# A change to a kernel

A Trainium2 kernel in raw Bass. Each change is traced through the code before it is run; then its result is given, and at the end why.

## The inputs

From the reference program:

~~~python
D_MODEL = 1024
BATCH = 1
SEQ = 256
DEPTH = 2
GRID_W = 64
CTX_LEN = 256
N_HEADS = 8
N_KV_HEADS = 2
HEAD_DIM = 128
Q_PER_KV = N_HEADS // N_KV_HEADS
ROPE_THETA = 10000.0
Q_BLOCK = 128
GLA_HEADS = 4
GLA_DK = D_MODEL // 2 // GLA_HEADS
GLA_DV = D_MODEL // GLA_HEADS
GLA_RANK = 16
GLA_TAU = 16.0
GLA_CHUNK = 64
CONV_CH = D_MODEL
CONV_WIDTH = 31
D_FF = -(-8 * D_MODEL // (3 * 256)) * 256
ALPHA = (2.0 * DEPTH) ** 0.25
BETA = (8.0 * DEPTH) ** -0.25
NORM_EPS = 1e-6
ATT_Q = N_HEADS * HEAD_DIM
ATT_KV = N_KV_HEADS * HEAD_DIM
GLA_K = GLA_HEADS * GLA_DK
GLA_V = GLA_HEADS * GLA_DV
N_BRANCH = 3
MEM_SPLITS = (ATT_KV, ATT_KV, GLA_K, GLA_V, 2 * GLA_RANK)
REST_SPLITS = (ATT_Q, GLA_K, GLA_V, 2 * CONV_CH, N_BRANCH * D_MODEL)
MEM_COLS = sum(MEM_SPLITS)
IN_COLS = MEM_COLS + sum(REST_SPLITS)
HEAD_DIM_2 = 64
FOX_HEADS = 4
NSA_HEADS = 8
NSA_KV_GROUPS = 2
DIL_HEADS = 4
MIX_WIDTH = (FOX_HEADS + NSA_HEADS + DIL_HEADS) * HEAD_DIM_2
ROPE_THETA_2 = 500000.0
def setup_inputs(seed=0):
    out = dict(first_inputs(seed))
    for name, value in second_inputs(seed + 1).items():
        if name != "x":
            out[name + "_2"] = value
    return out
def setup_inputs(seed=0):
    import zlib
    import numpy as np
    out = dict(_drawn_inputs(seed))
    spreads = {}
    factors = {'ctx': 3.836,
     'c_ctx': 3.323,
     'b_ada': 3.673,
     'q_norm': 39.428,
     'k_norm': 42.207,
     'gla_w_a2': 8.0,
     'gla_b_a': 5.391,
     'gla_norm': 60.843,
     'conv_b_dw': 8.0,
     'conv_ln_g': 31.841,
     'conv_ln_b': 28.435,
     'b_nsa_gate_2': 8.0,
     'cmp_pos_k_2': 4.086,
     'conv_b_2': 4.732}
    for name, (base, spread) in spreads.items():
        noise = np.random.default_rng([zlib.crc32(name.encode()), seed]).standard_normal(out[name].shape)
        drawn = base * np.exp(spread * noise) if base else spread * noise
        out[name] = jnp.asarray(drawn.astype(out[name].dtype))
    for name, factor in factors.items():
        out[name] = (out[name] * factor).astype(out[name].dtype)
    return out
~~~

## The kernel

This version passes the check below. Parts that the changes do not touch are left out, as marked.

~~~python
from contextlib import ExitStack
import numpy as np
import concourse.bass as bass
from concourse import mybir
ALU = mybir.AluOpType
ACT = mybir.ActivationFunctionType
AXX = mybir.AxisListType.X
F32 = mybir.dt.float32
F32R = mybir.dt.float32r
BF16 = mybir.dt.bfloat16
I32 = mybir.dt.int32
P = 128
DEPTH = 2
# ... lines 14 to 16 left out
NFF = 22
# ... lines 18 to 36 left out
    def up(self, *label):
        self.n += self.step
        self.at[label] = self.n
        return self.sem, self.step
    def also(self, *label):
        self.at[label] = self.n
    def to(self, *label):
        return self.sem, (self.at[label] if self.final else self.at.get(label, 1))
# ... lines 45 to 47 left out
    def wait_ge(self, sem, value):
        if self.reached.get(sem, 0) < value:
            self.reached[sem] = value
            self.engine.wait_ge(sem, value)
# ... lines 52 to 57 left out
def bc(ap, axis, n):
    a = ap.unsqueeze(axis)
    shape = list(a.shape)
    shape[axis] = n
    return a.to_broadcast(shape)
# ... lines 63 to 73 left out
def program(nc, A, out):
    with ExitStack() as ctx:
# ... lines 76 to 82 left out
        XT = sb("XT", [P, 8, 512])
        HT, at_ht = placed("HT", [P, 8, 512])
# ... lines 85 to 88 left out
        CM = sb("CM", [P, 8, P])
        Z, at_z = placed("Z", [P, 7168])
        CG = Z[:, 0:5120]
        LGX = Z[:, 5120:7168].rearrange("p (k n) -> p k n", k=4)
        RINGL = over("RINGL", [P, NSLOT, 1024], at_ring)
        HTR = over("HTR", [P, 8, 512], at_ht)
# ... lines 95 to 101 left out
        ARR = over("ARR", [P, 20480], at_ar)
        ROPE = sb("ROPE", [P, 2, 256])
# ... lines 104 to 107 left out
        SM = sb("SM", [P, 320])
        ROWS = sb("ROWS", [P, 1024])
        SCP = sb("SCP", [P, 8, 32])
        RS, at_rs = placed("RS", [P, 3, 512])
        RSR = over("RSR", [P, 3, 512], at_rs)
        banks = [ctx.enter_context(nc.psum_tensor(f"PS{i}", [P, 512], F32))[:, :] for i in range(8)]
        ONES, M1024, M256, M128, IDENT, R1, R2, _ = (CM[:, i, :] for i in range(8))
        EPS_COL = COL[:, NCOL:NCOL + 1]
        XA, CA, BOTH = slice(0, 256), slice(256, 512), slice(0, 512)
        X = XA
# ... lines 118 to 120 left out
        def col(name, l, i=0):
            c = COL_AT[name, l] + i
            return COL[:, c:c + 1]
        def view(a, n, m, src=None):
            return (AR if src is None else src)[:, a:a + n * m].rearrange("p (k n) -> p k n", k=n)
# ... lines 126 to 134 left out
        p_block, p_ada, p_norm, p_gla, p_att, p_mix = (
            signal(n) for n in ("pe_block", "pe_ada", "pe_norm", "pe_gla", "pe_att", "pe_mix"))
        a_upper, a_ada, a_norm, a_gla, a_att, a_merge, a_ffn, a_mix = (
            signal(n) for n in ("act_upper", "act_ada", "act_norm", "act_gla", "act_att", "act_merge", "act_ffn",
                                "act_mix"))
        d_ada, d_norm, d_gla, d_att, d_conv, d_merge, d_ffn, d_mix = (
            signal(n) for n in ("dve_ada", "dve_norm", "dve_gla", "dve_att", "dve_conv", "dve_merge", "dve_ffn",
                                "dve_mix"))
        g_lower, g_ht, g_norm = signal("pool_lower"), signal("pool_ht"), signal("pool_norm")
        RINGS = {"WH0": WH0, "WH1": WH1, "WH2": WH2}
        blocks, phases, splits = [], [], []
        bank_of, stage_block = {}, {}
        def ps(*label):
            return banks[bank_of.get(label, 0)]
        FOLD2 = COL[:, NCOL + 2:NCOL + 4]
        ROW = [ROWS[:, 0:512], ROWS[:, 512:1024]]
        MEAN, RSTD = RS[:, 0, 0:128], RS[:, 0, 128:256]
# ... lines 152 to 162 left out
        ATB = [view(19456 + 512 * i, 2, 256) for i in range(2)]
# ... lines 164 to 182 left out
        SQ = [AR[:, 17408 + 512 * i:17920 + 512 * i] for i in range(6)]
        MXC, NMC, DEN, REC = (SM[:, 64 + 16 * i:80 + 16 * i] for i in range(4))
# ... lines 185 to 190 left out
        HN = (of(HTH2), of(HTR))
# ... lines 192 to 205 left out
        QK = view(0, 16, 256)
        VX = AR[:, 4096:5632].rearrange("p (t h n) -> p t h n", t=2, h=6)
# ... lines 208 to 217 left out
        GQ = AR[:, 15360:15408].rearrange("p (t n) -> p t n", t=2)
# ... lines 219 to 224 left out
        BNG = CG[:, 416:464].rearrange("p (l n) -> p l n", l=2)
# ... lines 226 to 228 left out
        BFG = CG[:, 2400:2408].rearrange("p (l h) -> p l h", l=2)
# ... lines 230 to 232 left out
        LFT = SM[:, 272:296].rearrange("p (a t h) -> p a t h", a=3, t=2)
        MX, NMX, DN, RC = (SM[:, 32 + 48 * i:80 + 48 * i].rearrange("p (u q) -> p u q", q=2) for i in range(4))
        CM_ = [SM[:, 224 + 16 * i:240 + 16 * i].rearrange("p (u q) -> p u q", q=2) for i in range(3)]
        F2 = view(12288, 8, 256)
        FFV = view(0, NFF, 256)
        MP2 = (of(ZR, 5120, 256), of(ARR, 10240, 256))
        FP2 = (of(ARR, 5632, 256), of(ARR, 0, 256))
# ... lines 240 to 245 left out
        ROTATED = {4, 5, 6, 7, 8, 9, 10, 12, 13, 14, 15}
        FIRST_TILES = (0, 2, 1, 3)
        TILE_AT = dict(enumerate((12, 14, 13, 15, 10, 4, 8, 11, 5, 6, 7, 9)))
        MIX_AT = {14: 0, 17: 1, 20: 2, 23: 3}
        MIX_ROWS = (0, 1, 6, 7)
        WINDOWS_AT, COMPRESS_AT, SCORES_AT, TURNED_AT = 9, 15, 16, 18
        HIDDEN_AT = {10: (0, 0), 11: (0, 1), 12: (1, 0), 13: (1, 1)}
        FOLD_AT = {12: 0, 14: 1}
# ... lines 254 to 261 stand in the diff
            return (*nid, k) if p else (*nid, k, "x")
        def gla_heads(l):
            return [(l, seq, h) for seq in ((1, 0) if l == 0 else (0,)) for h in range(4)]
# ... lines 265 to 268 left out
        def tensor(e):
# ... lines 270 to 275 left out
            def take(*label, until):
                i = turn[0] % in_turn[0]
                turn[0] += 1
                return bank(i, *label, until=until)
# ... lines 280 to 285 left out
            def mm(out_, lhsT, rhs, start, stop):
                return e.matmul(out_, lhsT, rhs, start=start, stop=stop)
# ... lines 288 to 308 left out
            def project(name, l, ct, src, ready, cols, until, kt_total=8, order=range(8)):
                n_cols = cols.stop - cols.start
                o = take(name, l, ct, until=until)[:, 0:n_cols]
                hi, lo = src
                for k0 in range(0, kt_total, 8):
                    k = min(8, kt_total - k0)
                    n, up, low = load(A[name][l, ct, :, k0 * P:(k0 + k) * P], k * P)
                    for i, j in enumerate(order[0:k]):
                        kt = k0 + j
                        pe.wait_ge(*ready(kt))
                        w = slice(j * P, j * P + P)
                        mm(o, up[:, w], hi(kt, cols), k0 + i == 0, False)
                        mm(o, up[:, w], lo(kt, cols), False, False)
                        last = mm(o, low[:, w], hi(kt, cols), False, k0 + i == kt_total - 1)
# ... lines 323 to 329 stand in the diff
                    o = take(name, l, ct, until=until)[:, 0:cols.stop - cols.start]
                    work.append((name, ct, o, *load(A[name][l, ct, :, 0:1024], 1024, lower=False)))
                for k in range(8):
                    pe.wait_ge(*ready(k))
# ... lines 334 to 339 stand in the diff
                        t = mm(o, low[:, k * P:k * P + P], hi(k, cols), False, k == 7)
                    t.then_inc(*p_block.up(n))
                    p_block.also(name, l, ct)
                    stage_block[name, l, ct] = n
            def project_tok(name, l, g, tiles, width, per, src, ready, until, after=lambda q: None):
                os_ = [take(name, l, g, t, until=until(t)) for t in tiles]
                hi, lo = src
                for q in range(8 // per):
                    n, up, low = load(A[name][l, g * (8 // per) + q, :, 0:per * width], per * width)
                    pe.wait_ge(*ready(per * q + per - 1))
                    for o, t in zip(os_, tiles):
                        o, x = o[:, 0:width], slice(t * P, t * P + P)
                        for j in range(per):
                            kt, w = per * q + j, slice(j * width, (j + 1) * width)
                            mm(o, hi(kt, x), up[:, w], kt == 0, False)
                            mm(o, lo(kt, x), up[:, w], False, False)
                            last = mm(o, hi(kt, x), low[:, w], False, kt == 7)
                    last.then_inc(*p_block.up(n))
                    after(q)
                p_block.also(name, l, g)
                stage_block[name, l, g] = n
# ... lines 361 to 389 left out
            def in_strips(o, src, start, stop):
                w = src.shape[-1] // 4
                for j in range(4):
                    t = mm(o[32 * j:32 * j + 32, 0:w], M1024[:, 0:32], src[:, w * j:w * j + w], start, stop)
                return t
            def out_of_strips(o, row, n):
                w = n // 4
                for j in range(4):
                    t = mm(o[:, w * j:w * j + w], IDENT[:, 32 * j:32 * j + 1].to_broadcast([P, P]), row[:, 0:w],
                           True, True)
                return t
            def layernorm(nid, src, ready, cols):
# ... lines 402 to 484 left out
                        o = take("sums", *heads[n], tile, until=(a_gla, "sums", *heads[n], tile))
# ... lines 486 to 490 left out
                        t.then_inc(*p_gla.up("sums", *heads[n], tile))
# ... lines 492 to 592 left out
                    out_of_strips(o, RSA[i % 4], n).then_inc(*p_att.up("scale", l, i))
# ... lines 594 to 678 left out
            for l in range(DEPTH):
                last = l == DEPTH - 1
# ... lines 681 to 688 left out
                halves = [("w_glu", i % 2 * 8 + i // 2, (a_merge if i % 2 else d_merge, "glu", l, i // 2))
# ... lines 690 to 724 left out
                layernorm(("p", l, 1), XT, lambda k: pe.wait_ge(*d_merge.to("res", l, "w_out", k)), cols)
                layernorm(("m", l, 2), XT, lambda k: pe.wait_ge(*a_norm.to("post", l, 1, k)), cols)
# ... lines 727 to 729 left out
                for j in range(1, NFF):
                    if j > 1:
                        project("w_ff_gate", l, j, HB, h3, cols, (a_ffn, "gate", l, j))
                    project("w_ff_up", l, j, HB, h3, cols, (d_ffn, "ff", l, j))
                    if j % 4 == 3:
                        fill(1)
                for ct in range(8):
                    residual(l, "w_ff_down", ct, FP, lambda k: d_ffn.to("lo", l, k), NFF)
                layernorm(("p", l, 2), XT, lambda k: pe.wait_ge(*d_merge.to("res", l, "w_ff_down", k)), cols)
                if not last:
# ... lines 740 to 757 stand in the diff
                        o = take("forget", l, until=(a_mix, "ct8", l))
                        pe.wait_ge(*d_mix.to("lf", l))
                        mm(o[0:4, 0:128], LFT[:, 2, 0, :], TRI, True, True)
# ... lines 761 to 767 stand in the diff
                mm(o, R2, QK[:, i, :], True, True).then_inc(*p_mix.up("rot", l, i))
            def mix_rows(l, n):
                kt = MIX_ROWS[n]
                if n == 0:
                    for i in range(4):
                        bank(3 + i, "w_mix", l, i, until=(a_mix, "fsq", l, "w_mix", i))
# ... lines 774 to 780 left out
                t.then_inc(*p_block.up(b))
# ... lines 782 to 840 left out
            def compressed(l):
# ... lines 842 to 844 left out
                halves = o[:, 0:256].rearrange("p (u two n) -> p two u n", two=2, n=16)
# ... lines 846 to 860 left out
            def attention2(l, h):
                def weigh(u):
# ... lines 863 to 869 left out
                    if kind == "fox":
                        pe.wait_ge(*a_mix.to("ct8", l))
                        one = IDENT[0:4, u:u + 1].to_broadcast([4, P])
# ... lines 873 to 923 left out
            def mix_out(l, name, src, ready, kt_total, at):
# ... lines 925 to 927 left out
                for ct in range(9):
                    if ct < 8:
                        project(name, l, ct, src, ready, X, (a_mix, "fsq", l, name, ct), kt_total)
                    if ct:
                        pe.wait_ge(*a_mix.to("fsq", l, name, ct - 1))
                        t = in_strips(bm, sq[:, ct - 1, :], ct == 1, ct == 8)
                t.then_inc(*p_mix.up("ms", l, name))
                mix_scale(l, name)
# ... lines 936 to 950 stand in the diff
        def scalar(e):
            act = Waits(e)
            up_at, up_end = [0], [0]
            ada_at = [0, 0, 0]
            def uppers(n):
                while up_at[0] < min(n + 1, up_end[0]):
                    b = up_at[0]
                    up_at[0] += 1
                    _, width, name, j, before = blocks[b]
                    if name is None:
                        continue
                    act.wait_ge(*block_in[b % NSLOT].to(b))
                    if before is not None:
                        act.wait_ge(*p_block.to(before))
                    e.activation(RINGS[name][:, j, 0:width], RING[:, b % NSLOT, 0:width], ACT.Copy).then_inc(
                        *a_upper.up(b))
# ... lines 967 to 970 left out
            def ahead(*label):
                b = stage_block[label]
                rounded = [s for s in splits if b < s <= b + NSLOT - 1]
                uppers(max([b] + rounded[:2]))
            def product(*label):
                ahead(*label)
                act.wait_ge(*p_block.to(*label))
            def copy(out_, in_, f=ACT.Copy, bias=0.0, scale=1.0):
                return e.activation(out_, in_, f, bias=bias, scale=scale)
# ... lines 980 to 997 left out
            def layernorm(nid, dst, cols, done, then=None):
                n = cols.stop - cols.start
                act.wait_ge(*p_norm.to("means", *nid))
                act.wait_ge(*done)
                copy(MEAN[:, 0:n // 4], ps("means", *nid)[:, 0:n // 4]).then_inc(*a_norm.up("mean", *nid))
                fill(1)
                for h in range(4):
                    ks = slice(2 * h, 2 * h + 2)
                    act.wait_ge(*d_norm.to("sub", *nid, h))
                    copy(SQN[:, ks, 0:n], dst[:, ks, cols], ACT.Square).then_inc(*a_norm.up("sq", *nid, h))
                fill(1)
                act.wait_ge(*p_norm.to("var", *nid))
                root(RSTD[:, 0:n // 4], ps("var", *nid)[:, 0:n // 4], done).then_inc(*a_norm.up("sd", *nid))
                if then is not None:
                    then()
            def modulate(nid, cols, shift, scale, upper, done, then):
# ... lines 1014 to 1020 left out
                act.wait_ge(*d_ada.to("one", 12 * l + 2 * scale + 1))
# ... lines 1022 to 1024 left out
            def modulate_tile(nid, p, c, k, shift, scale, upper):
                l = nid[1]
                if c.stop == CA.stop:
                    act.wait_ge(*d_norm.to("mul", *part(nid, k, p)))
                    copy(HT[:, k, CA], HT[:, k, CA], ACT.Identity, MOD[:, l, 8 * shift + k, 1:2],
                         MOD[:, l, 8 * scale + k, 1:2]).then_inc(*a_norm.up("aff", *nid, k))
                    act.wait_ge(*a_norm.to("aff", *nid, k))
                if c.start == XA.start:
                    act.wait_ge(*d_norm.to("aff", *nid, k))
                copy(upper(k, c), HT[:, k, c]).then_inc(*a_norm.up("hi", *part(nid, k, p)))
            def post(l, i, cols, done, then=None):
# ... lines 1036 to 1045 stand in the diff
            def post_tile(l, i, k, cols):
                act.wait_ge(*d_norm.to("mul", "p", l, i, k))
                copy(XT[:, k, cols], XT[:, k, cols], ACT.Identity, col(f"ln{i}_b", l, k),
                     col(f"ln{i}_g", l, k)).then_inc(*a_norm.up("post", l, i, k))
            def gla_gates(l, seq, tile):
# ... lines 1051 to 1059 left out
                for d in range(2):
                    act.wait_ge(*a_gla.to("abs", l, seq, tile, d))
                    copy(G2[d], G2[d], ACT.Exp, scale=-1.0).then_inc(*a_gla.up("gexp", l, seq, tile, d))
# ... lines 1063 to 1116 left out
                            copy(XE[:, 4 * i:4 * i + 4, :], ps("sums", *heads[n], i).rearrange("p (k n) -> p k n", k=4),
                                 ACT.Exp, scale=1.0 / 16).then_inc(*a_gla.up("sums", *heads[n], i))
# ... lines 1119 to 1160 left out
            def att_projections(l):
                items = att_items(l)
                def raw(i):
                    name, ct, dst, cols, _ = items[i]
                    product(name, l, ct)
                    copy(dst, ps(name, l, ct)[:, 0:cols.stop]).then_inc(*a_att.up("raw", l, i))
# ... lines 1167 to 1189 left out
            def attend(l, who, q0, nk):
                n = nk * P
                def weigh(u):
# ... lines 1193 to 1196 left out
                    e.activation(SQ[u % 5][:, 0:n], ps("score", l, who, u)[:, 0:n], ACT.Exp, bias=NMC[:, c],
                                 scale=SCALE1, accum_out=DEN[:, c]).then_inc(*a_att.up("exp", l, who, u))
# ... lines 1199 to 1323 left out
            for l in range(DEPTH):
                last = l == DEPTH - 1
# ... lines 1326 to 1366 left out
                modulate(("m", l, 2), cols, 3, 4, HB[0], d_norm.to("mul", "p", l, 1, 7),
                         lambda: uppers(stage_block["w_ff_gate", l, 1]))
                ffn(l)
                residual(l, "w_ff_down", 5)
                if last:
                    post(l, 2, cols, d_norm.to("mul", "m", l, 2, 7), lambda: phase(4))
                else:
# ... lines 1374 to 1387 stand in the diff
                root(RSTD[:, 0:64], ps("rms", *nid)[:, 0:64],
# ... lines 1389 to 1411 stand in the diff
                copy(LFT[:, 1], LFT[:, 1], ACT.Exp, scale=-1.0).then_inc(*a_mix.up("lf2", l))
                act.wait_ge(*a_mix.to("lf2", l))
                copy(LFT[:, 1], LFT[:, 1], ACT.Ln, bias=1.0).then_inc(*a_mix.up("lf3", l))
                for i in FIRST_TILES:
                    tile2(l, i)
                    if i == 1:
                        act.wait_ge(*p_mix.to("forget", l))
# ... lines 1419 to 1425 stand in the diff
            def compress_hidden(l, a):
                act.wait_ge(*p_mix.to("hid", l, a))
                copy(HID[:, a], ps("hid", l, a)[:, 0:64].rearrange("p (j n) -> p j n", j=2)[:, :, 0:30],
# ... lines 1429 to 1437 left out
            def compressed(l):
                flat = PC.rearrange("p u q n -> p (u q) n")
                act.wait_ge(*d_mix.to("pcs", l))
                copy(flat, flat, ACT.Exp, scale=SCALE2).then_inc(*a_mix.up("pce", l))
# ... lines 1442 to 1446 left out
            def attention2(l):
                def weigh(u):
# ... lines 1449 to 1451 left out
                    for qt, w in HALVES:
                        t = e.activation(PQ[u % 4][:, w], ps("w2", l, u)[:, w], ACT.Exp, bias=NMX[:, u, qt:qt + 1],
                                         scale=SCALE2, accum_out=DN[:, u, qt:qt + 1])
# ... lines 1455 to 1498 left out
            def mix_out(l, name, at):
                sq = view(at, 8, 256)
                if name == "w_mix":
                    for i in range(4):
# ... lines 1503 to 1505 left out
                        copy(sq[:, 2 * i:2 * i + 2, :], b, ACT.Square).then_inc(*a_mix.up("fsq", l, name, i))
                else:
                    for ct in range(8):
                        product(name, l, ct)
                        b = ps(name, l, ct)[:, 0:256]
                        copy(F2[:, ct, :], b)
# ... lines 1512 to 1521 stand in the diff
                    copy(conv_tile(j), ps("w_up", l, j)[:, 0:256], ACT.Identity, col("conv_b_2", l, j),
                         CVW[:, 88 + j:89 + j]).then_inc(*a_ffn.up("conv", l, j))
                for j in range(NFF + 1):
                    if j < NFF:
                        one(j)
                        one(j + NFF)
                        act.wait_ge(*d_ffn.to("conv", l, j))
                        copy(conv_tile(j), conv_tile(j), ACT.Silu).then_inc(*a_ffn.up("silu", l, j))
                    if j:
# ... lines 1531 to 1541 stand in the diff
            return TB[(j // NFF + 2 * (j % NFF)) % 4][:, 0:256]
        def vector(e):
            dve = Waits(e)
            ada_at = [0, 0, 0]
            def tt(out_, a, b, op):
                return e.tensor_tensor(out_, a, b, op)
# ... lines 1548 to 1551 left out
            def stt(out_, a, s, b, op0, op1):
                return e.scalar_tensor_tensor(out=out_, in0=a, scalar=s, in1=b, op0=op0, op1=op1)
            def ada_mod(a):
# ... lines 1555 to 1558 left out
                tt(m, ps("ada_turn", a)[:, 0:8].rearrange("p (c n) -> p c n", n=2), bc(COL[:, c:c + 4], 2, 2),
                   ALU.add).then_inc(*d_ada.up("mod", a))
                if g // 2 in (1, 4):
                    dve.wait_ge(*d_ada.to("mod", a))
                    ts(m, m, 1.0, None, ALU.add).then_inc(*d_ada.up("one", a))
# ... lines 1564 to 1574 left out
            def layernorm(nid, src, dst, cols, then=lambda p, c, k: None):
# ... lines 1576 to 1592 left out
            def lowers(nid, full, upper, lower, cols, order=range(8)):
                for k in order:
                    dve.wait_ge(*a_norm.to("hi", *nid, k))
                    tt(lower(k, cols), full[:, k, cols], upper(k, cols), ALU.subtract).then_inc(
                        *d_norm.up("lo", *nid, k))
# ... lines 1598 to 1627 left out
            def gla_outputs(l, side):
# ... lines 1629 to 1677 left out
                def grams(u):
# ... lines 1679 to 1681 left out
                    dst = ATB[n % 2][:, tile, tile * P:tile * P + P]
# ... lines 1683 to 1685 left out
                    for i in range(7):
                        src = (b1 if i < 4 else b2)[:, (i % 4) * P:(i % 4) * P + P]
# ... lines 1688 to 1805 left out
            def glu(l, side):
                n = cols_of(l).stop
                for ct in range(8):
                    first = l == 0 and ct == 5
# ... lines 1810 to 1921 left out
            def tables():
# ... lines 1923 to 1937 left out
                for n, shift in ((1, 0.0), (0, 0.25)):
# ... lines 1939 to 1946 left out
                    step(stt(r, k, -c1, ang, ALU.mult, ALU.add))
                    yield True
                    step(stt(r, k, -c2, r, ALU.mult, ALU.add))
                    yield True
                    step(stt(r, k, -c3, r, ALU.mult, ALU.add))
                    yield True
                    step(ts(r, r, float(2.0 * np.pi * shift), 3.1415925, ALU.add, ALU.min))
# ... lines 1954 to 1959 stand in the diff
            dve.wait_ge(*x_in.to("all"))
            for l in range(DEPTH):
                last = l == DEPTH - 1
# ... lines 1963 to 1966 left out
                e.memset(GLRT[32:33, :], 1.0).then_inc(*d_gla.up("one", l))
# ... lines 1968 to 1993 left out
                if not last:
                    ada_at[:] = 12, 12, 24
                layernorm(("p", l, 1), XT, XT, cols)
# ... lines 1997 to 2035 stand in the diff
                        src = QK[64 * g:64 * g + 64, tile, :]
                        e.tensor_copy(TK[0:64, a, g, :], src)
                        t = e.tensor_copy(TK[64:128, a, g, 0:255], src[:, 1:256])
# ... lines 2039 to 2048 left out
            def compressed(l):
                m, d, r = CM_
                for par in range(2):
                    src = ps("cscore", l)[:, 0:256].rearrange("p (u q two n) -> p two u q n", u=4, q=2, two=2)[:, par, :, :, 0:15]
                    pc = PC.rearrange("p (u two) q n -> p two u q n", two=2)[:, par]
                    dve.wait_ge(*p_mix.to("cscore", l))
                    e.tensor_copy(pc, src).then_inc(*d_mix.up("pc", l, par))
# ... lines 2056 to 2077 left out
            def attention2(l):
# ... lines 2079 to 2086 left out
                def scale(u):
# ... lines 2088 to 2111 left out
                def values(u):
                    kind, par, q, k, v, o_, br, _ = UNITS[u]
                    if par and kind == "sel":
# ... lines 2115 to 2117 left out
                        tt(MIX[64:128, o_, :], MIX[64:128, o_, :], b[64:128, 256:512], ALU.add).then_inc(
                            *d_mix.up("mix", l, u))
                def lower(u):
                    kind, par, q, k, v, o_, br, _ = UNITS[u]
                    if par and kind != "win":
                        dve.wait_ge(*a_mix.to("mp", l, o_))
                        tt(MP2[1](o_, X), MIX[:, o_, :], MP2[0](o_, X), ALU.subtract).then_inc(*d_mix.up("mp", l, o_))
                for i in range(ROUNDS2 + 1):
                    if i < 24:
# ... lines 2127 to 2134 stand in the diff
                        compressed(l)
                    if 0 <= i - 3 < 24:
                        turn_over(i - 3)
                    if 0 <= i - 4 < 24:
                        values(i - 4)
                    if 0 <= i - 5 < 24:
                        lower(i - 5)
            def mix_out(l, name, norm):
                r = RSTD[:, 0:64]
                dve.wait_ge(*a_mix.to("sd", l, name))
# ... lines 2145 to 2160 stand in the diff
                        *d_ffn.up("tap1", l, j))
# ... lines 2162 to 2186 stand in the diff
            pool = Waits(e)
            low_at = [0]
            def lowers(n):
                while low_at[0] < n:
                    b = low_at[0]
                    low_at[0] += 1
                    _, width, name, j, _ = blocks[b]
                    if name is None:
                        continue
                    pool.wait_ge(*a_upper.to(b))
                    i = b % NSLOT
                    e.tensor_tensor(RINGL[:, i, 0:width], RING[:, i, 0:width], RINGS[name][:, j, 0:width],
                                    ALU.subtract).then_inc(*g_lower.up(b))
            def norm_lower(nid, p, c, k, upper, lower):
# ... lines 2201 to 2211 stand in the diff
                parts = norm_parts(("m", l, 1), BOTH)
                for k in range(8):
                    norm_lower(("m", l, 1), *parts[0], k, *HA)
                if l:
                    for k in range(8):
                        lowers(stage_block["w_glu", l, 0] + min(2 * k + 5, 16))
                        norm_lower(("m", l, 1), *parts[1], k, *HA)
                lowers(stage_block["gla", l])
                pool.wait_ge(*p_block.to("w_qg", l, 3))
                for k in range(8):
                    t = e.tensor_tensor(HT[:, k, :], ARR[:, 512 * k:512 * k + 512], HTR[:, k, :], ALU.add)
                t.then_inc(*g_ht.up(l))
# ... lines 2224 to 2234 stand in the diff
            load_at = [0]
            def loads(n):
                while load_at[0] < n:
# ... lines 2238 to 2240 left out
                    if b >= NSLOT:
                        sp.wait_ge(*p_block.to(b - NSLOT))
# ... lines 2243 to 2245 left out
            e.dma_start(SM[:, 0:16], A["cc"]).then_inc(*const_in.up("all"))
            e.dma_start(XT[:, :, 0:256], A["x"]).then_inc(*x_in.up("x"))
            e.dma_start(XT[:, :, 256:512], A["ctx"]).then_inc(*x_in.up("all"))
# ... lines 2249 to 2254 left out
            e.dma_start(ROPE[:, :, :], A["rope1"]).then_inc(*rope_in.up("all"))
# ... lines 2256 to 2395 left out
    cut = lambda lo, n: w[:, :, lo:lo + n]
# ... lines 2397 to 2461 left out
~~~

## The check

Each version is built for the chip and then run in the instruction-level simulator with its race detector on. The run must end, and the outputs must be finite and agree with the reference within bounds. A version can fail by a data race, a semaphore race, a deadlock, NaN or inf, wrong values, a read of memory that it has not written, or a refusal by the build. The simulator fills memory that was never written with NaN and refuses most reads of bytes that still belong to an earlier tile.

## Change 1, to the kernel above

~~~diff
--- before.py
+++ after.py
@@ -254,8 +254,10 @@
         ROUNDS2 = 28
         def mix_bank(u):
             return 7 if u >= 12 else 6 + UNITS[u][5] % 2
+        RR, ROPER = RS[:, 1, 0:256], RS[:, 2, :].rearrange("p (s n) -> p s n", s=2)
+        RCOL = SM[:, 300:302]
         def qk_ready(i):
-            return (d_mix, "rot") if i in ROTATED else (a_mix, "raw")
+            return (d_mix, "rot" if i in ROTATED else "raw")
         def norm_parts(nid, cols):
             return ((0, XA), (1, CA)) if nid == ("m", 1, 1) else ((1, cols),)
         def part(nid, k, p):
@@ -323,7 +325,7 @@
                     last.then_inc(*p_block.up(n))
                 p_block.also(name, l, ct)
                 stage_block[name, l, ct] = n
-            def group(l, items, src, ready, cols):
+            def group(l, items, src, ready, cols, after=lambda k: None):
                 hi, lo = src
                 work = []
                 for name, ct, until in items:
@@ -334,6 +336,7 @@
                     for name, ct, o, n, up, low in work:
                         mm(o, up[:, k * P:k * P + P], hi(k, cols), k == 0, False)
                         mm(o, up[:, k * P:k * P + P], lo(k, cols), False, False)
+                    after(k)
                 for name, ct, o, n, up, low in work:
                     pe.wait_ge(*g_lower.to(n))
                     for k in range(8):
@@ -740,18 +743,32 @@
                     fill_all()
                     ring("WH0")
                     layernorm(("m", l + 1, 1), XT, lambda k: pe.wait_ge(*a_norm.to("post", l, 2, k)), BOTH)
-            def normed(nid, ready):
-                o = take("rms", *nid, until=(a_norm, "rsd", *nid))
-                for k in range(8):
-                    pe.wait_ge(*a_norm.to("rsq", *nid, k))
-                    t = in_strips(o, view({1: 14336, 2: 18432}[nid[1]], 8, 256)[:, k, :], k == 0, k == 7)
-                t.then_inc(*p_norm.up("rms", *nid))
-                o = take("rrstd", *nid, until=(d_norm, "nmul", *nid, 7))
+            def normed(nid, k):
+                if k == 0:
+                    take("rms", *nid, until=(a_norm, "rsd", *nid))
+                pe.wait_ge(*a_norm.to("rsq", *nid, k))
+                t = in_strips(ps("rms", *nid), view({1: 14336, 2: 18432}[nid[1]], 8, 256)[:, k, :], k == 0, k == 7)
+                if k == 7:
+                    t.then_inc(*p_norm.up("rms", *nid))
+            def normed_out(nid):
+                o = take("rrstd", *nid, until=(d_norm, "rr", *nid))
                 pe.wait_ge(*d_norm.to("rrstd", *nid))
-                out_of_strips(o, RSTD, 256).then_inc(*p_norm.up("rrstd", *nid))
+                t = out_of_strips(o, RSTD, 256)
+                if nid[1] == 1:
+                    for q in range(4):
+                        r = 64 * (q % 2)
+                        t = mm(o[r:r + 64, 256 + q // 2:257 + q // 2], RSTD[:, 0:64], IDENT[:, 32 * q:32 * q + 1],
+                               True, True)
+                t.then_inc(*p_norm.up("rrstd", *nid))
             def projections2(l, h):
-                project_tok("w_t1", l, 0, range(2), 284, 2, HN, h, lambda t: (d_mix, "t1", l, t))
-                project_tok("w_t0", l, 0, range(2), 512, 2, HN, h, lambda t: (a_mix, "t0", l, t))
+                def sums(q):
+                    normed((l, 1), 2 * q)
+                    normed((l, 1), 2 * q + 1)
+                def factors(q):
+                    if q == 0:
+                        normed_out((l, 1))
+                project_tok("w_t1", l, 0, range(2), 284, 2, HN, h, lambda t: (d_mix, "t1", l, t), sums)
+                project_tok("w_t0", l, 0, range(2), 512, 2, HN, h, lambda t: (a_mix, "t0", l, t), factors)
                 for i in FIRST_TILES:
                     tile2(l, i, h)
                     if i == 1:
@@ -761,7 +778,7 @@
                         mm(o[0:4, 128:256], LFT[:, 2, 0, :], ONES, True, False)
                         mm(o[0:4, 128:256], LFT[:, 2, 1, :], TRI, False, True).then_inc(*p_mix.up("forget", l))
             def tile2(l, i, h):
-                project("w_in2", l, i, HN, h, X, (a_mix, "raw", l, i))
+                project("w_in2", l, i, HN, h, X, (a_mix if i in ROTATED else d_mix, "raw", l, i))
             def rotate2(l, i):
                 o = take("rot2", l, i, until=(d_mix, "rots", l, i))[:, 0:256]
                 pe.wait_ge(*a_mix.to("raw", l, i))
@@ -936,15 +953,14 @@
             in_turn[0] = 8
             ring("WH2")
             for l in range(DEPTH):
-                normed((l, 1), None)
-                projections2(l, lambda k: g_norm.to("nlo", l, 1, k))
-                attention2(l, lambda k: g_norm.to("nlo", l, 1, k))
+                projections2(l, lambda k: d_norm.to("nlo", l, 1, k))
+                attention2(l, lambda k: d_norm.to("nlo", l, 1, k))
                 mix_rest(l)
-                normed((l, 2), None)
-                h = lambda k: g_norm.to("nlo", l, 2, k)
+                h = lambda k: d_norm.to("nlo", l, 2, k)
                 halves = [("w_up", i % 2 * NFF + i // 2, (d_ffn, "conv", l, i % 2 * NFF + i // 2))
                           for i in range(2 * NFF)]
-                group(l, halves[0:3], HN, h, X)
+                group(l, halves[0:3], HN, h, X, lambda k: normed((l, 2), k))
+                normed_out((l, 2))
                 for name, ct, until in halves[3:]:
                     project(name, l, ct, HN, h, X, until)
                 mix_out(l, "w_down", FP2, lambda k: d_ffn.to("lo2", l, k), NFF, 14336)
@@ -1036,10 +1052,6 @@
                 nid = ("p", l, i)
                 layernorm(nid, XT, cols, done, then)
                 if nid == ("p", 1, 2):
-                    for k in range(8):
-                        act.wait_ge(*d_norm.to("mul", *nid, k))
-                        copy(view(14336, 8, 256)[:, k, :], XT[:, k, X], ACT.Square, col("ln2_b", 1, k),
-                             col("ln2_g", 1, k)).then_inc(*a_norm.up("rsq", 0, 1, k))
                     return
                 for k in range(8):
                     post_tile(l, i, k, cols)
@@ -1374,14 +1386,17 @@
                     post(l, 2, cols, d_norm.to("mul", "m", l, 2, 7))
                     fill_all()
                     modulate(("m", 1, 1), BOTH, 0, 1, HA[0], d_norm.to("mul", "p", 0, 2, 7), lambda: phase(2))
-            def normed(nid, then):
+            def normed(nid, name, then):
                 l, i = nid
-                first = nid == (0, 1)
-                if first:
-                    post_tile(1, 2, 0, X)
-                    post_tile(1, 2, 1, X)
-                for k in range(0 if first else 8):
-                    act.wait_ge(*d_mix.to("xt", *((l - 1, "w_down") if i == 1 else (l, "w_mix")), k))
+                then()
+                for k in range(8):
+                    if nid == (0, 1):
+                        post_tile(1, 2, k, X)
+                        act.wait_ge(*a_norm.to("post", 1, 2, k))
+                    else:
+                        act.wait_ge(*d_mix.to("xt", *((l - 1, "w_down") if i == 1 else (l, "w_mix")), k))
+                    copy(HN[0](k, X), XT[:, k, X], ACT.Identity, scale=col(name, l, k)).then_inc(
+                        *a_norm.up("nhi", *nid, k))
                     copy(view({1: 14336, 2: 18432}[i], 8, 256)[:, k, :], XT[:, k, X], ACT.Square).then_inc(
                         *a_norm.up("rsq", *nid, k))
                 act.wait_ge(*p_norm.to("rms", *nid))
@@ -1389,23 +1404,18 @@
                      d_norm.to("mul", "p", 1, 2, 7) if nid == (0, 1) else
                      d_mix.to("xt", *((l - 1, "w_down") if i == 1 else (l, "w_mix")), 7)).then_inc(
                              *a_norm.up("rsd", *nid))
-                then()
-                for k in range(2 if first else 8, 8):
-                    post_tile(1, 2, k, X)
-                for k in range(8):
-                    act.wait_ge(*d_norm.to("nmul", *nid, k))
-                    copy(HN[0](k, X), HT[:, k, X]).then_inc(*a_norm.up("nhi", *nid, k))
             def projections2(l):
                 product("w_t1", l, 0)
+                act.wait_ge(*d_norm.to("rr", l, 1))
                 for t in range(2):
-                    copy(VX[:, t, 4:6, :], ps("w_t1", l, 0, t)[:, 0:256].rearrange("p (h n) -> p h n", h=2)).then_inc(
-                        *a_mix.up("v1", l, t))
+                    copy(VX[:, t, 4:6, :], ps("w_t1", l, 0, t)[:, 0:256].rearrange("p (h n) -> p h n", h=2),
+                         ACT.Identity, scale=RCOL[:, t:t + 1]).then_inc(*a_mix.up("v1", l, t))
                     act.wait_ge(*d_mix.to("t1", l, t))
                     copy(GQ[:, t, :], GQ[:, t, :], ACT.Sigmoid).then_inc(*a_mix.up("gq", l, t))
                 product("w_t0", l, 0)
                 for t in range(2):
-                    copy(VX[:, t, 0:4, :], ps("w_t0", l, 0, t).rearrange("p (h n) -> p h n", h=4)).then_inc(
-                        *a_mix.up("t0", l, t))
+                    copy(VX[:, t, 0:4, :], ps("w_t0", l, 0, t).rearrange("p (h n) -> p h n", h=4),
+                         ACT.Identity, scale=RCOL[:, t:t + 1]).then_inc(*a_mix.up("t0", l, t))
                 act.wait_ge(*d_mix.to("t1", l, 1))
                 copy(LFT[:, 1], LFT[:, 0], ACT.Abs).then_inc(*a_mix.up("lf1", l))
                 act.wait_ge(*a_mix.to("lf1", l))
@@ -1419,7 +1429,8 @@
                         copy(CT8, ps("forget", l)[0:4, 0:256], scale=-8.0).then_inc(*a_mix.up("ct8", l))
             def tile2(l, i):
                 product("w_in2", l, i)
-                copy(QK[:, i, :], ps("w_in2", l, i)[:, 0:256]).then_inc(*a_mix.up("raw", l, i))
+                if i in ROTATED:
+                    copy(QK[:, i, :], ps("w_in2", l, i)[:, 0:256]).then_inc(*a_mix.up("raw", l, i))
             def compress_sums(l, a):
                 act.wait_ge(*p_block.to("hidden", l, a))
                 copy(HIDP[:, a, :], ps("hidden", l, a)[:, 0:256]).then_inc(*a_mix.up("hidp", l, a))
@@ -1512,10 +1523,11 @@
                         copy(sq[:, ct, :], b, ACT.Square).then_inc(*a_mix.up("fsq", l, name, ct))
                 act.wait_ge(*p_mix.to("ms", l, name))
                 root(RSTD[:, 0:64], ps("mms", l, name)[:, 0:64],
-                     d_norm.to("nmul", l, 1 if name == "w_mix" else 2, 7)).then_inc(*a_mix.up("sd", l, name))
+                     p_norm.to("rrstd", l, 1 if name == "w_mix" else 2)).then_inc(*a_mix.up("sd", l, name))
             def ffn2(l):
                 def one(j):
-                    product("w_up", l, j)
+                    ahead("w_up", l, j)
+                    act.wait_ge(*d_ffn.to("scaled", l, j))
                     if j % NFF >= 2:
                         act.wait_ge(*d_ffn.to("ff2", l, j % NFF - 2))
                     act.wait_ge(*cvw_in.to(2 + l))
@@ -1531,11 +1543,11 @@
                         act.wait_ge(*d_ffn.to("ff2", l, j - 1))
                         copy(FP2[0](j - 1, X), FFV[:, j - 1, :]).then_inc(*a_ffn.up("hi2", l, j - 1))
             for l in range(DEPTH):
-                normed((l, 1), lambda: uppers(stage_block["w_t1", l, 0]))
+                normed((l, 1), "attn_pre_norm_2", lambda: uppers(stage_block["w_t1", l, 0]))
                 projections2(l)
                 attention2(l)
                 mix_out(l, "w_mix", 18432)
-                normed((l, 2), lambda: uppers(stage_block["w_up", l, 1]))
+                normed((l, 2), "ffn_pre_norm_2", lambda: uppers(stage_block["w_up", l, 1]))
                 ffn2(l)
                 mix_out(l, "w_down", 14336)
         def conv_tile(j):
@@ -1954,6 +1966,14 @@
                     yield True
                     ts(r, r, -3.1415925, None, ALU.max).then_inc(*d_mix.up("arg", n))
                     yield True
+            def norm_lower(nid, k):
+                l, i = nid
+                dve.wait_ge(*a_norm.to("nhi", *nid, k))
+                stt(HN[1](k, X), XT[:, k, X], col(("attn_pre_norm_2", "ffn_pre_norm_2")[i - 1], l, k), HN[0](k, X),
+                    ALU.mult, ALU.subtract).then_inc(*d_norm.up("nlo", *nid, k))
+            def entry(p, c, k):
+                if k >= 3:
+                    norm_lower((0, 1), k - 3)
             e.memset(SCP[:, :, :], 0.0).then_inc(*d_ada.up("zero"))
             dve.wait_ge(*const_in.to("all"))
             ada_at[:] = 0, 0, 4
@@ -1997,39 +2017,49 @@
                 modulate(("m", l, 2), cols, 3, 4)
                 ffn(l, tables() if last else None)
                 residual(l, "w_ff_down")
-                layernorm(("p", l, 2), XT, XT, cols)
+                layernorm(("p", l, 2), XT, XT, cols, entry if last else lambda p, c, k: None)
+                if last:
+                    for k in range(5, 8):
+                        norm_lower((0, 1), k)
                 if not last:
                     fill_all()
                     modulate(("m", 1, 1), BOTH, 0, 1)
-            def normed(nid, name):
-                l, i = nid
+            def normed(nid):
                 dve.wait_ge(*a_norm.to("rsd", *nid))
                 r = RSTD[:, 0:64]
                 e.reciprocal(r, r).then_inc(*d_norm.up("rrstd", *nid))
-                r = ps("rrstd", *nid)[:, 0:256]
+                r = ps("rrstd", *nid)
                 dve.wait_ge(*p_norm.to("rrstd", *nid))
-                for k in range(8):
-                    if nid == (0, 1):
-                        dve.wait_ge(*a_norm.to("post", 1, 2, k))
-                    stt(HT[:, k, X], XT[:, k, X], col(name, l, k), r, ALU.mult, ALU.mult).then_inc(
-                        *d_norm.up("nmul", *nid, k))
+                if nid[1] == 1:
+                    e.tensor_copy(RCOL, r[:, 256:258])
+                e.tensor_copy(RR, r[:, 0:256]).then_inc(*d_norm.up("rr", *nid))
+                dve.wait_ge(*d_norm.to("rr", *nid))
+                if nid[1] == 1:
+                    tt(ROPER, ROPE[:, :, :], bc(RR, 1, 2), ALU.mult).then_inc(*d_norm.up("roper", *nid))
+            def raw2(l, i):
+                dve.wait_ge(*p_block.to("w_in2", l, i))
+                tt(QK[:, i, :], ps("w_in2", l, i)[:, 0:256], RR, ALU.mult).then_inc(*d_mix.up("raw", l, i))
             def projections2(l):
                 for t in range(2):
                     b = ps("w_t1", l, 0, t)
                     dve.wait_ge(*a_mix.to("v1", l, t))
-                    tt(LFT[:, 0, t, :], b[:, 256:260], BFG[:, l, :], ALU.add)
-                    tt(GQ[:, t, :], b[:, 260:284], BNG[:, l, :], ALU.add).then_inc(*d_mix.up("t1", l, t))
+                    stt(LFT[:, 0, t, :], b[:, 256:260], RCOL[:, t:t + 1], BFG[:, l, :], ALU.mult, ALU.add)
+                    stt(GQ[:, t, :], b[:, 260:284], RCOL[:, t:t + 1], BNG[:, l, :], ALU.mult, ALU.add).then_inc(
+                        *d_mix.up("t1", l, t))
                 dve.wait_ge(*a_mix.to("lf3", l))
                 stt(LFT[:, 2], LFT[:, 0], 0.0, LFT[:, 1], ALU.min, ALU.subtract).then_inc(*d_mix.up("lf", l))
+                for i in FIRST_TILES:
+                    raw2(l, i)
             def rotate2(l, i):
                 dst, tmp = QK[:, i, :], TB[i % 2][:, 0:256]
+                dve.wait_ge(*d_norm.to("roper", l, 1))
                 dve.wait_ge(*p_mix.to("rot", l, i))
-                tt(tmp, ps("rot2", l, i)[:, 0:256], ROPE[:, 1, :], ALU.mult).then_inc(*d_mix.up("rots", l, i))
-                tt(dst, dst, ROPE[:, 0, :], ALU.mult).then_inc(*d_mix.up("cos", l, i))
+                tt(tmp, ps("rot2", l, i)[:, 0:256], ROPER[:, 1, :], ALU.mult).then_inc(*d_mix.up("rots", l, i))
+                tt(dst, dst, ROPER[:, 0, :], ALU.mult).then_inc(*d_mix.up("cos", l, i))
                 dve.wait_ge(*d_mix.to("cos", l, i))
                 tt(dst, dst, tmp, ALU.add).then_inc(*d_mix.up("rot", l, i))
             def compress_windows(l):
-                dve.wait_ge(*a_mix.to("raw", l, 11))
+                dve.wait_ge(*d_mix.to("raw", l, 11))
                 dve.wait_ge(*d_mix.to("rot", l, 8))
                 for a, tile in ((0, 8), (1, 11)):
                     for g in range(2):
@@ -2127,8 +2157,8 @@
                         weigh(i)
                     if 0 <= i - 1 < 24:
                         scale(i - 1)
-                    if i - 1 in TILE_AT and TILE_AT[i - 1] in ROTATED:
-                        rotate2(l, TILE_AT[i - 1])
+                    if i - 1 in TILE_AT:
+                        (rotate2 if TILE_AT[i - 1] in ROTATED else raw2)(l, TILE_AT[i - 1])
                     if i == WINDOWS_AT:
                         compress_windows(l)
                     if i == SCORES_AT:
@@ -2145,16 +2175,23 @@
                 e.reciprocal(r, r).then_inc(*d_mix.up("frstd", l, name))
                 r = ps("frstd", l, name)[:, 0:256]
                 dve.wait_ge(*p_mix.to("frstd", l, name))
-                for k in range(9):
+                nid = (l, 2) if name == "w_mix" else (l + 1, 1)
+                for k in range(10):
                     if k < 8:
                         stt(F2[:, k, :], F2[:, k, :], col(norm, l, k), r, ALU.mult, ALU.mult).then_inc(
                             *d_mix.up("fn", l, name, k))
-                    if k:
+                    if 0 <= k - 1 < 8:
                         dve.wait_ge(*d_mix.to("fn", l, name, k - 1))
                         tt(XT[:, k - 1, X], XT[:, k - 1, X], F2[:, k - 1, :], ALU.add).then_inc(
                             *d_mix.up("xt", l, name, k - 1))
+                    if k >= 2 and nid[0] < DEPTH:
+                        norm_lower(nid, k - 2)
             def ffn2(l):
-                def one(j):
+                def scaled(j):
+                    b = ps("w_up", l, j)[:, 0:256]
+                    dve.wait_ge(*p_block.to("w_up", l, j))
+                    tt(b, b, RR, ALU.mult).then_inc(*d_ffn.up("scaled", l, j))
+                def two_taps(j):
                     tp, b = conv_tile(j), ps("w_up", l, j)
                     dve.wait_ge(*a_ffn.to("conv", l, j))
                     stt(tp[:, 1:256], b[:, 0:255], CVW[:, 44 + j:45 + j], tp[:, 1:256], ALU.mult, ALU.add).then_inc(
@@ -2162,25 +2199,30 @@
                     dve.wait_ge(*d_ffn.to("tap1", l, j))
                     stt(tp[:, 2:256], b[:, 0:254], CVW[:, j:j + 1], tp[:, 2:256], ALU.mult, ALU.add).then_inc(
                         *d_ffn.up("conv", l, j))
-                for j in range(NFF + 1):
-                    if j < NFF:
-                        one(j)
-                        one(j + NFF)
-                    if j:
-                        dve.wait_ge(*a_ffn.to("hi2", l, j - 1))
-                        tt(FP2[1](j - 1, X), FFV[:, j - 1, :], FP2[0](j - 1, X), ALU.subtract).then_inc(
-                            *d_ffn.up("lo2", l, j - 1))
-                    if j < NFF:
-                        dve.wait_ge(*a_ffn.to("silu", l, j))
-                        dve.wait_ge(*d_ffn.to("conv", l, j + NFF))
-                        tt(FFV[:, j, :], conv_tile(j), conv_tile(j + NFF), ALU.mult).then_inc(*d_ffn.up("ff2", l, j))
+                def lower(j):
+                    dve.wait_ge(*a_ffn.to("hi2", l, j))
+                    tt(FP2[1](j, X), FFV[:, j, :], FP2[0](j, X), ALU.subtract).then_inc(*d_ffn.up("lo2", l, j))
+                for n in range(2 * NFF + 1):
+                    if n < 2 * NFF:
+                        scaled(n % 2 * NFF + n // 2)
+                    if n:
+                        j = (n - 1) // 2
+                        two_taps((n - 1) % 2 * NFF + j)
+                        if n % 2 == 0:
+                            if j:
+                                lower(j - 1)
+                            dve.wait_ge(*a_ffn.to("silu", l, j))
+                            dve.wait_ge(*d_ffn.to("conv", l, j + NFF))
+                            tt(FFV[:, j, :], conv_tile(j), conv_tile(j + NFF), ALU.mult).then_inc(
+                                *d_ffn.up("ff2", l, j))
+                lower(NFF - 1)
             dve.wait_ge(*cg_in.to(1))
             for l in range(DEPTH):
-                normed((l, 1), "attn_pre_norm_2")
+                normed((l, 1))
                 projections2(l)
                 attention2(l)
                 mix_out(l, "w_mix", "attn_post_norm_2")
-                normed((l, 2), "ffn_pre_norm_2")
+                normed((l, 2))
                 ffn2(l)
                 mix_out(l, "w_down", "ffn_post_norm_2")
         def gpsimd(e):
@@ -2201,11 +2243,6 @@
                 pool.wait_ge(*a_norm.to("hi", *part(nid, k, p)))
                 e.tensor_tensor(lower(k, c), HT[:, k, c], upper(k, c), ALU.subtract).then_inc(
                     *g_norm.up("lo", *part(nid, k, p)))
-            def rms_lowers(l, i):
-                for k in range(8):
-                    pool.wait_ge(*a_norm.to("nhi", l, i, k))
-                    e.tensor_tensor(HN[1](k, X), HT[:, k, X], HN[0](k, X), ALU.subtract).then_inc(
-                        *g_norm.up("nlo", l, i, k))
             pool.wait_ge(*const_in.to("all"))
             for l in range(DEPTH):
                 lowers(stage_block["w_glu", l, 0] + 1)
@@ -2224,11 +2261,6 @@
                 lowers(stage_block["w_ff_gate", l, 0] + 1)
                 for k in range(8):
                     norm_lower(("m", l, 2), 1, cols_of(l), k, *HB)
-            for l in range(DEPTH):
-                lowers(stage_block["w_t1", l, 0] + 1)
-                rms_lowers(l, 1)
-                lowers(stage_block["w_up", l, 0] + 1)
-                rms_lowers(l, 2)
             lowers(len(blocks))
         def sync(e):
             sp = Waits(e)
~~~

### Trace

1. Hunks in order.
- H1: new views `RR = RS[:, 1, 0:256]`, `ROPER = RS[:, 2, :]`, `RCOL = SM[:, 300:302]`; `qk_ready` always names `d_mix`.
- H2, H3: `group` gains `after(k)`.
- H4: PE `normed` split per k; `normed_out` adds four matmuls into columns 256:258 of bank "rrstd", `until` now `(d_norm, "rr")`; both are called inside `project_tok`.
- H5: `tile2` bank release by `d_mix` for unrotated tiles.
- H6: PE main loop waits on `d_norm "nlo"`.
- H7: ACT Square loop removed from `post`.
- H8, H9: ACT `normed` writes `HN[0]` straight from `XT`, increments "nhi", "rsq"; `VX` copies scaled by `RCOL`, after a wait on "rr".
- H10: ACT raw copy only for `ROTATED`.
- H11, H12: `root` waits on `p_norm "rrstd"`; `ffn2` waits on `d_ffn "scaled"`.
- H13: DVE `norm_lower`, `entry`.
- H14: DVE `normed` fills `RCOL`, `RR`, `ROPER`; `raw2`; scaled `LFT`, `GQ`.
- H15 to H17: `raw2` in `attention2`; `norm_lower` in `mix_out`; `scaled` in place in PSUM.
- H18, H19: Pool `rms_lowers` and its calls removed.

2. Bank turns, l = 0, `in_turn` = 8, first take at b. w_t1 takes b, b+1; "rms" b+2 (at q = 0); w_t0 b+3, b+4; "rrstd" b+5; tiles 0, 2 take b+6, b+7; tile 1 takes b, released by `(d_mix, "t1", l, 0)`. The w_t1 and "rms" groups interleave in different banks, so no `start` clears the other's bits.

3. Cycle between PE, ACT and DVE at l = 0? PE w_t1 q = 0 waits "nlo" 1; DVE `norm_lower` waits "nhi"; ACT k: `post_tile` waits `d_norm "mul" p 1 2 k`, then "post", "nhi", "rsq". `entry` waits only for "nhi" k−3, which needs "mul" k−3. Where the DVE `layernorm` calls `then` is left out. ACT runs `then()` first: `uppers(stage_block["w_t1", l, 0])`, the q = 3 block. Its wait `p_block.to(before)` depends on the ring depth of WH2, which is left out. After "rms", ACT does `root`, DVE `reciprocal`, PE `normed_out` after w_t0 q = 0, DVE "rr", ACT v1. ACT's `product("w_t1")` needs only block q = 3, issued before "rms" ends. The printed waits form a chain.

4. The column matmuls. `in_strips` leaves the statistic of token 64j + c at partitions 32j..32j+31, column c. `mm(o[r:r+64, 256 + q//2], RSTD[:, 0:64], IDENT[:, 32q])` gives out[m] = RSTD[32q, m], token 64q + m. q = 0, 1 fill column 256 (tokens 0..127), q = 2, 3 column 257. So `RCOL[p, t]` is token 128t + p. Every matmul has `start` and `stop`; the Trainium skill, "PSUM — Partial Sum Buffer", says such a matmul clears bits and not data, so columns 0:256 survive.

5. Who else owns the new bytes? `RS[:, 0]` holds `MEAN`, `RSTD`; rows 1 and 2 are separate. `SM`: `LFT` ends at 296, `CM_` at 272, `RC` at 224, so 300:302 is free. Other users of `RS[:, 1:3]` or `RSR` are left out. "rr" sits on the second copy, and `dve.wait_ge(*d_norm.to("rr"))` precedes the `ROPER` multiply; `rotate2` waits "roper". At l = 1 the rewrite follows DVE `attention2` of l = 0, which depended on ACT's `RCOL` readers through "t1" and "lf3".

6. Bank w_t1 is read by ACT (0:256), then DVE after "v1" t, as the wait `a_mix.to("v1", l, t)` enforces. For unrotated tiles only DVE reads the w_in2 bank and its "raw" releases it. For `TILE_AT` order 12, 14, 13, 15, 10, 4, 8, 11, 5, 6, 7, 9 only 11 takes `raw2`, at i = 8; `compress_windows` at i = 9 waits `d_mix "raw" 11`. Linear scaling: rotation acts on features, `RR` on tokens, so `ROPER` carries the factor correctly.

7. hi/lo split. ACT writes hi = round(XT·g); DVE writes lo = XT·g − hi after "nhi". `HN[1]` is a view of `HTR`, written by DVE directly; `XT` is not rewritten until DVE `mix_out`, whose "frstd" wait follows all PE projections. In `mix_out`, k = 2..9 lowers tiles 0..7; `XT[k−2]` was added at step k−1, and "nhi" follows ACT's wait on "xt". For "w_down" at l = 1, `nid[0]` = 2 skips it. `then()` for (l, 2) needs only blocks before `group`'s three loads, subject to the same unseen ring depth.

8. Removed Pool block. It held waits on "nhi", increments of `g_norm "nlo"`, and `lowers` calls. All "nlo" readers now use `d_norm`. `lowers(len(blocks))` runs the remainder in order, each behind `a_upper`.

9. `RSTD` overwrite in ACT `mix_out`: the last reader is PE `normed_out`, and `root` waits `p_norm "rrstd"`. In ACT `normed`, `root` waits "rms" on PE, later than the "frstd" matmuls, which DVE's "xt" 7 follows.

10. `ffn2` on bank "w_up" j. DVE `scaled` after `p_block`; ACT after "scaled"; DVE taps after `a_ffn "conv"`; release at `d_ffn "conv"`. One engine at a time, fp32 write, one PSUM tile as input. DVE order: n=0 s(0); n=1 s(22), taps(0); n=2 s(1), taps(22), ff2(0); n=3 s(23), taps(1); n=4 s(2), taps(23), lower(0), ff2(1). ACT: one(0), one(22), silu(0), one(1), one(23), silu(1), hi2(0), one(2). Does ACT wait on something DVE reaches later? silu(0) needs taps(0), n=1. one(23) needs s(23), n=3; silu(1) needs taps(1), n=3; hi2(0) needs ff2(0), n=2; lower(0) at n=4 then proceeds. one(2) needs ff2(0), which also frees `TB[0]`. Last: n=44 taps(43), lower(20), ff2(21); then lower(21). ACT's `ahead` precedes each wait on "scaled". s(1) at n=2 needs "rr" already done, and `group` finished before `normed_out`; banks: three w_up, "rms", "rrstd", five of eight.

11. `group` interleave: PE waits "nlo" k, then "rsq" k; ACT gives "nhi" k before "rsq" k. The squares at 18432 reuse `sq` of "w_mix", whose PE reads end before "ms", upstream of "xt". At 14336 for (0, 1) the writes now come later than before. `F2` spans 12288..14336 and does not overlap.

12. Weighing. No printed line shows an unordered access, a cycle or a wrong index. The open points are the WH2 ring depth under the early `then()`, possible users of `RS[:, 1:3]`, and the `RCOL` copy that carries no increment of its own. The riskiest new access is the in-place PSUM write in `scaled`, closed by `act.wait_ge(*d_ffn.to("scaled", l, j))` and `dve.wait_ge(*a_ffn.to("conv", l, j))`. The forecast is a pass, with deadlock or a race as the lesser possibilities.

Verdict before the run: it passes the check (chance of passing: 62 in 100).

### Result

The version passed the check. It also gave the right result on a Trainium2 chip.

## Why change 1 passed

A near version deadlocked:

~~~text
DeadlockException: Deadlock detected!
simulate(): machine quiescent with 31 timeline(s) still parked — deadlock:
  core 0 I-12610: parked on SemWait { wait: SyncWait { sync_type: semaphore, id: 140, ant_name: Some("pool_lower"), wait_mode: sem_ge_imm, wait_value: Some(358), wait_reg: None }, receive_overhead_ns: 12 }
  core 0 I-21271: parked on SemWait { wait: SyncWait { sync_type: semaphore, id: 120, ant_name: Some("pe_norm"), wait_mode: sem_ge_imm, wait_value: Some(41), wait_reg: None }, receive_overhead_ns: 8 }
[cut]
~~~

From that version to this one:

~~~diff
--- before.py
+++ after.py
@@ -1389,4 +1389,5 @@
             def normed(nid, name, then):
                 l, i = nid
+                then()
                 for k in range(8):
                     if nid == (0, 1):
@@ -1404,5 +1405,4 @@
                      d_mix.to("xt", *((l - 1, "w_down") if i == 1 else (l, "w_mix")), 7)).then_inc(
                              *a_norm.up("rsd", *nid))
-                then()
             def projections2(l):
                 product("w_t1", l, 0)
~~~

The change makes the statistic depend on the weight blocks. PE `normed((l, 1), k)` now runs as `after(q)` inside `project_tok("w_t1", ...)`, so `p_norm "rms"` is incremented at k = 7, after all four blocks q = 0..3 are multiplied. Each block needs ACT's copy in `uppers` and Pool's subtract, which waits on `pool.wait_ge(*a_upper.to(b))`.

The deciding rule comes from the code: ACT must issue those copies before it parks on `act.wait_ge(*p_norm.to("rms", *nid))`. The line `then()` at the head of ACT's `normed` does so, through `uppers(stage_block["w_t1", l, 0])`.

In the near version `then()` stands after `root`. ACT waits for "rms", PE waits for the lower half of a "w_t1" block, and Pool waits for a copy that ACT has not issued. The message shows I-12610 parked on `pool_lower` at 358 and I-21271 parked on `pe_norm` at 41, likely PE in `load` and ACT before `root`. The message names neither engine, and the body of `load` is left out.

The kernel before the change also had `then()` after `root`. There PE ran `normed((l, 1), None)` before `projections2`, so "rms" needed no weight block. No chip run of the late placement is shown; the version after the change gave the right result there.

The trace in hindsight. Step 3 decided it: it noted "ACT runs `then()` first" and found a chain, but never asked what that order prevents. Step 12 ranked `scaled` as the riskiest access; the near run points at the position of `then()`.

One detail of step 5 is false: "t1" is a `d_mix` signal that DVE increments and ACT waits on, so it does not order DVE behind ACT's readers of `RCOL`. The waits that do are `a_mix.to("v1", l, t)` and `a_mix.to("lf3", l)`, so the step's conclusion stands. 

Steps 3 and 7 rested on the unseen WH2 ring depth, step 3 also on the DVE `layernorm`, step 5 on unseen users of `RS[:, 1:3]`. The simulator run ended with no race, which settles these and the `RCOL` copy without an increment for the check; the chip run gave right values.

To carry over. When PE work that another engine waits for is moved inside a loop over weight blocks, check that the waiting engine issues its copies of those blocks before that wait. Follow the signal back through every engine that prepares the blocks, Pool included.
